# A change to a kernel

A Trainium2 kernel in Tile. Each change is traced through the code before it is run; then its result is given, and at the end why.

## The inputs

From the reference program:

~~~python
D_MODEL = 1024
BATCH = 1
SEQ = 1024
DEPTH = 2
GRID_W = 64
CTX_LEN = 256
HEAD_DIM = 64
A_Q_HEADS = 4
A_KV_HEADS = 2
B_Q_HEADS = 4
B_KV_HEADS = 2
WINDOW = 128
Q_BLOCK = 128
LRU_WIDTH = 512
LRU_BLOCKS = 8
CONV_W = 4
CONV_LEFT = CONV_W // 2
LRU_C = 8.0
D_FF = 4 * D_MODEL
ROPE_BASE = 10000.0
EPS = 1e-6
NEG_INF = -1e30
A_Q = A_Q_HEADS * HEAD_DIM
A_KV = A_KV_HEADS * HEAD_DIM
B_Q = B_Q_HEADS * HEAD_DIM
B_KV = B_KV_HEADS * HEAD_DIM
IN_WIDTHS = (A_Q, A_KV, A_KV, B_Q, B_KV, B_KV, LRU_WIDTH, LRU_WIDTH)
IN_WIDTH = sum(IN_WIDTHS)
MIX_WIDTH = A_Q + B_Q + LRU_WIDTH
kernel_name = 'hybrid_headgroup_diffusion_block'
_drawn_inputs = setup_inputs
def setup_inputs(seed: int = 0) -> dict:
    key = jax.random.key(seed)
    ks = jax.random.split(key, 24)
    def nrm(k, shape, scale):
        return jax.random.normal(k, shape, jnp.float32) * scale
    def gain(k, shape):
        return 1.0 + 0.05 * jax.random.normal(k, shape, jnp.float32)
    hb = LRU_WIDTH // LRU_BLOCKS
    s = jax.random.uniform(ks[19], (DEPTH, 2, LRU_WIDTH), jnp.float32, 0.9, 0.999) ** (1.0 / LRU_C)
    return {
        'x': nrm(ks[0], (BATCH, SEQ, D_MODEL), 1.0),
        'c': nrm(ks[1], (BATCH, D_MODEL), 1.0),
        'ctx': nrm(ks[2], (BATCH, CTX_LEN, D_MODEL), 1.0),
        'c_ctx': nrm(ks[3], (D_MODEL,), 1.0),
        'w_mod': nrm(ks[4], (DEPTH, D_MODEL, 6 * D_MODEL), 0.5 * D_MODEL ** -0.5),
        'b_mod': nrm(ks[5], (DEPTH, 6 * D_MODEL), 0.01),
        'g_pre_mix': gain(ks[6], (DEPTH, D_MODEL)),
        'g_post_mix': gain(ks[7], (DEPTH, D_MODEL)),
        'g_pre_mlp': gain(ks[8], (DEPTH, D_MODEL)),
        'g_post_mlp': gain(ks[9], (DEPTH, D_MODEL)),
        'w_in': nrm(ks[10], (DEPTH, D_MODEL, IN_WIDTH), D_MODEL ** -0.5),
        'g_q_a': gain(ks[11], (DEPTH, HEAD_DIM)),
        'g_k_a': gain(ks[12], (DEPTH, HEAD_DIM)),
        'sink_b': nrm(ks[13], (DEPTH, B_Q_HEADS), 0.5),
        'conv_w': nrm(ks[14], (DEPTH, CONV_W, LRU_WIDTH), CONV_W ** -0.5),
        'conv_b': nrm(ks[15], (DEPTH, LRU_WIDTH), 0.01),
        'lru_w_a': nrm(ks[16], (DEPTH, 2, LRU_BLOCKS, hb, hb), hb ** -0.5),
        'lru_b_a': nrm(ks[17], (DEPTH, 2, LRU_WIDTH), 0.01),
        'lru_w_i': nrm(ks[18], (DEPTH, 2, LRU_BLOCKS, hb, hb), hb ** -0.5),
        'lru_b_i': nrm(ks[20], (DEPTH, 2, LRU_WIDTH), 0.01),
        'lru_lambda': jnp.log(s) - jnp.log1p(-s),
        'w_out': nrm(ks[21], (DEPTH, MIX_WIDTH, D_MODEL), MIX_WIDTH ** -0.5),
        'w_mlp_in': nrm(ks[22], (DEPTH, D_MODEL, D_FF), D_MODEL ** -0.5),
        'w_mlp_out': nrm(ks[23], (DEPTH, D_FF, D_MODEL), D_FF ** -0.5),
    }
def setup_inputs(seed=0):
    import zlib
    import numpy as np
    out = dict(_drawn_inputs(seed))
    spreads = {}
    factors = {'g_post_mix': 2.797,
     'g_post_mlp': 2.69,
     'g_q_a': 8.0,
     'g_k_a': 8.0,
     'sink_b': 64.0,
     'conv_b': 3.991,
     'lru_b_a': 39.116,
     'lru_b_i': 8.0}
    for name, (base, spread) in spreads.items():
        noise = np.random.default_rng([zlib.crc32(name.encode()), seed]).standard_normal(out[name].shape)
        drawn = base * np.exp(spread * noise) if base else spread * noise
        out[name] = __import__('jax').numpy.asarray(drawn.astype(out[name].dtype))
    for name, factor in factors.items():
        out[name] = (out[name] * factor).astype(out[name].dtype)
    return out
~~~

## The kernel

This version passes the check below. Parts that the changes do not touch are left out, as marked.

~~~python
from contextlib import ExitStack
import numpy as np
import concourse.bass as bass
import concourse.tile as tile
from concourse import mybir
from concourse._compat import with_exitstack
F32 = mybir.dt.float32
F32R = mybir.dt.float32r
AF = mybir.ActivationFunctionType
ALU = mybir.AluOpType
AX = mybir.AxisListType
PSUM = bass.MemoryType.PSUM
DRAM = bass.MemoryType.DRAM
P = 128
DM = 1024
SEQ = 1024
CTX = 256
DEPTH = 2
KD = DM // P
DFF = 4096
NFF = DFF // P
GRID_W = 64
HD = 64
ROPE_BASE = 10000.0
EPS = 1e-6
NEG = -1e30
LN_HALF = float(np.log(0.5))
J = 6
QKC = ((2, "ka", True, 1), (6, "kb", False, 0), (0, "a0", True, 0), (1, "a1", True, 0),
       (4, "b0", False, 0), (5, "b1", False, 0))
XGR = (8, 9, 12, 10, 13, 11, 14, 15)
AHEAD = {"in": 2, "v": 2, "out": 2, "w1": 1, "w2": 1}
LO_DVE = ("in", "v")
SQ_POOL = (2, 5, 7)
PRE_POOL = (2, 4, 6)
TOK = (512, 512, 256)
CT = 2
XR0, GR0 = 8, 12
SHUF = [(i + 16) % 32 for i in range(32)]
@with_exitstack
def tile_hybrid_backbone(ctx: ExitStack, tc: tile.TileContext, x, ctxt, cc, w_mod, b_mod, gains,
# ... lines 42 to 44 left out
    const = ctx.enter_context(tc.tile_pool(name="const", bufs=1))
    dram = ctx.enter_context(tc.tile_pool(name="scratch", bufs=1, space=DRAM))
    upool = ctx.enter_context(tc.tile_pool(name="u", bufs=48))
    cpool = ctx.enter_context(tc.tile_pool(name="c", bufs=24))
    ppool = ctx.enter_context(tc.tile_pool(name="p", bufs=19))
    rawp = ctx.enter_context(tc.tile_pool(name="raw", bufs=3))
    wsp = ctx.enter_context(tc.tile_pool(name="wsp", bufs=3))
    small = ctx.enter_context(tc.tile_pool(name="small", bufs=2))
    ps_mm = ctx.enter_context(tc.tile_pool(name="ps_mm", bufs=3, space=PSUM))
    ps_sc = ctx.enter_context(tc.tile_pool(name="ps_sc", bufs=4, space=PSUM))
    ps_pv = ctx.enter_context(tc.tile_pool(name="ps_pv", bufs=1, space=PSUM))
    vec = nc.vector
# ... lines 57 to 62 left out
    def act(out, in_, func, **kw):
        want = tset.get(func)
        if want is not None and want != win["set"]:
            ld = nc.scalar.preload_act_table_set(want)
            for i in win["ins"]:
                tc.add_manual_dep(ld.ins, i.name, nosync, reason="table set")
            win.update(set=want, load=ld.ins, ins=[])
        r = nc.scalar.activation(out, in_, func, **kw)
        if want is not None:
            tc.add_manual_dep(r.ins, win["load"].name, nosync, reason="table set")
            win["ins"].append(r.ins)
        return r
    def weave(*pairs):
        live = [[g, rate, 0.0] for g, rate in pairs]
        while live:
            it = min(live, key=lambda v: v[2])
            it[2] += 1.0 / it[1]
            try:
                next(it[0])
            except StopIteration:
                live.remove(it)
                continue
            yield
    def chain(*gens):
        for g in gens:
            yield from g
    def run(g):
        for _ in g:
            pass
    def f(ap):
        return ap.bitcast(F32)
    def utile(tt, dt=F32, name="ut"):
        if tt == CT:
            return cpool.tile([P, CTX], dt, tag="c", name=name + "c")
        return upool.tile([P, 512], dt, tag="u", name=name)
    def ptile(n=512, dt=F32, name="pt"):
        return ppool.tile([P, n], dt, tag="p", name=name)
    def mmtile(n=512, name="mmt"):
        return ps_mm.tile([P, n], F32, tag="mm", name=name)
    def sctile(n=512, name="sct"):
        return ps_sc.tile([P, n], F32, tag="sc", name=name)
    def load_const(src, shape, name):
        t = const.tile(shape, F32, name=name)
        nc.sync.dma_start(out=t, in_=src)
        return t
# ... lines 108 to 110 left out
    def x_in(tt, k):
        if tt == CT:
            return ctxt[:, k, :]
        return x[:, k, 512 * tt:512 * tt + 512]
    def start_x(tt):
        xt0[tt] = [utile(tt, name="xt") for k in range(KD)]
        for k in range(KD):
            nc.sync.dma_start(out=xt0[tt][k], in_=x_in(tt, k))
# ... lines 119 to 130 left out
    kc = const.tile([P, 3], F32, name="kc")
# ... lines 132 to 135 left out
    mean_sb = const.tile([P, P], F32, name="mean_sb")
    vec.memset(mean_sb, 1.0 / DM)
    ones_sb = const.tile([P, HD], F32, name="ones_sb")
    vec.memset(ones_sb, 1.0)
    scol = const.tile([P, KD, 32], F32, name="scol")
    gp.memset(scol, 0.0)
    csig = const.tile([P, KD, 2], F32, name="csig")
# ... lines 143 to 146 left out
    sp = const.tile([P, 6, nl], F32, name="sp")
# ... lines 148 to 155 left out
    for _ in range(4):
# ... lines 157 to 167 left out
    nsp = const.tile([P, DEPTH, 2, 4], F32, name="nsp")
    vec.scalar_tensor_tensor(th, ser, 2.0, th, ALU.mult, ALU.add)
    vec.tensor_scalar(nsp.rearrange("p a b c -> p (a b c)"), th, -4.0, None, ALU.mult)
    def rstd_of(ps, n):
        l = ptile(n, name="rl")
        act(l, ps, AF.Ln, bias=c_eps)
        y0 = ptile(n, name="ry0")
        act(y0, l, AF.Exp, scale=-0.5)
        vec.scalar_tensor_tensor(l, ps, EPS, y0, ALU.add, ALU.mult)
        vec.scalar_tensor_tensor(l, l, -0.5, y0, ALU.mult, ALU.mult)
        vec.scalar_tensor_tensor(y0, l, 1.5, y0, ALU.add, ALU.mult)
        return y0
    def sum_squares(tiles, n, res):
        acc = [None, None]
        for k, t in enumerate(tiles):
            s = ptile(n, name="sq")
            act(s, t, AF.Square)
            i = 1 if k in SQ_POOL else 0
            if acc[i] is None:
                acc[i] = s
            else:
                (gp if i else vec).tensor_tensor(acc[i], acc[i], s, ALU.add)
            yield
        if acc[1] is not None:
            vec.tensor_tensor(acc[0], acc[0], acc[1], ALU.add)
        ps = mmtile(n, "ssq")
        mm(ps, mean_sb, acc[0], start=True, stop=True)
        res.append(rstd_of(ps, n))
        yield
    for tt in (2, 0):
        rs0[tt] = []
        run(sum_squares(xt0[tt], TOK[tt], rs0[tt]))
    lrubh = const.tile([P, DEPTH, 2, 2, 4], F32, name="lrubh")
    gp.tensor_scalar(lrubh, lrub_sb, 0.5, None, ALU.mult)
    sink8 = const.tile([P, DEPTH, 4], F32, name="sink8")
    gp.tensor_scalar(sink8, sink_sb, 8.0, None, ALU.mult)
    idr_sb = const.tile([P, P], F32R, name="idr_sb")
    vec.tensor_copy(idr_sb, id_sb)
    mc = const.tile([P, 4, P], F32R, name="mc")
    gp.memset(f(mc), 0.0)
    mods = [const.tile([P, 48, 2], F32, name=f"mods{l}") for l in range(DEPTH)]
    def mod_block(l, b, early=False):
        pg = mmtile(256, "pg")
        for hf in range(2):
            if early:
                raws = [upool.tile([P, 2, 256], F32, tag="u", name="rawe") for _ in range(2)]
                for i, r in enumerate(raws):
                    nc.sync.dma_start(out=r, in_=w_mod[l, b, hf, :, 2 * i:2 * i + 2, :])
                cols = [raws[k // 2][:, k % 2, :] for k in range(4)]
            else:
                raw = rawp.tile([P, 4, 256], F32, tag="raw", name="rawm")
                nc.sync.dma_start(out=raw, in_=w_mod[l, b, hf])
                cols = [raw[:, k, :] for k in range(4)]
            for k in range(4):
                mm(pg[32 * k:32 * k + 32, :], scol[:, 4 * hf + k, :], cols[k],
                   start=(hf == 0), stop=(hf == 1), skip_group_check=True)
        mod_finish()
        rs = small.tile([P, 256], F32, tag="rs", name="rs")
        act(rs, pg, AF.Copy)
        modp.append((l, b, rs))
    modp = []
    def mod_finish():
        while modp:
            l, b, rs = modp.pop()
            pt = mmtile(4, "ptm")
            for i in range(2):
                mm(pt[:, 2 * i:2 * i + 2], rs[:, P * i:P * i + P], sel_sb, start=True, stop=True,
                   skip_group_check=True)
            vec.tensor_tensor(mods[l][:, 2 * b:2 * b + 2, :], pt.rearrange("p (a b) -> p a b", a=2),
                              bm_sb[:, l, 2 * b:2 * b + 2, :], ALU.add)
    coef = [const.tile([P, 4, KD, 2], F32, name=f"coef{l}") for l in range(DEPTH)]
    def make_coef(l, j, k0=0, k1=KD):
        which, gi, plus = ((1, 0, 1.0), (2, 1, 0.0), (4, 2, 1.0), (5, 3, 0.0))[j]
        for s in range(2):
            vec.scalar_tensor_tensor(coef[l][:, j, k0:k1, s], mods[l][:, 8 * which + k0:8 * which + k1, s], plus,
                                     g_sb[:, l, gi, k0:k1], ALU.add, ALU.mult)
    def co(l, j, k, tt):
        s = 1 if tt == CT else 0
        return coef[l][:, j, k, s:s + 1]
    def shift(l, which, k, tt):
        s = 1 if tt == CT else 0
        return mods[l][:, 8 * which + k, s:s + 1]
    xs = [[dram.tile([P, TOK[tt]], F32, name=f"xs{tt}_{k}") for k in range(KD)] for tt in range(3)]
    plan = []
    for l in range(DEPTH):
        plan += [("in", l, c, 0) for c, *_ in QKC]
        plan += [("in", l, c, 0) for c in XGR]
        plan += [("v", l, 0, 0), ("v", l, 1, 0)]
        plan += [("in", l, c, 1) for c, *_ in QKC]
        plan += [("out", l, n, g) for g in range(2) for n in range(KD)]
        seq = list(range(NFF)) + list(range(J)) * (2 if l < DEPTH - 1 else 1)
        for i in range(len(seq) + 1):
# ... lines 260 to 265 left out
    def issue_w():
        if wq["next"] >= len(plan):
            return
        kind, l, i, _ = key = plan[wq["next"]]
# ... lines 270 to 272 left out
        raw = rawp.tile(shape, F32, tag="raw", name="raw")
        wq["dma"] = nc.sync.dma_start(out=raw, in_=src).ins
        hi = wsp.tile(shape, F32R, tag="hi", name="whi")
        act(hi, raw, AF.Copy)
        lo = wsp.tile(shape, F32R, tag="lo", name="wlo")
        (vec if kind in LO_DVE else gp).tensor_tensor(lo, raw, f(hi), ALU.subtract)
        wt[key] = (hi, lo)
    def weight(*key):
        ahead = plan.index(key) + AHEAD[key[0]]
        while wq["next"] <= min(ahead, len(plan) - 1):
            issue_w()
        return wt.pop(key)
    def late(dma):
        if wq["dma"] is not None:
            tc.add_manual_dep(dma.ins, wq["dma"].name, nosync, reason="behind the weights")
    def dense(ps, w, xin):
        hi, lo = w
        n = len(xin)
        for k in range(n):
            xh, xl = xin[k]
            mm(ps, hi[:, k, :], xh, start=(k == 0), stop=False)
            mm(ps, hi[:, k, :], xl, start=False, stop=False)
            mm(ps, lo[:, k, :], xh, start=False, stop=(k == n - 1))
    def prenorm(l, j, which, tt, xt, dst, rstd=None):
        n = TOK[tt]
        if rstd is None:
            rstd = []
            yield from sum_squares(xt, n, rstd)
        rstd = rstd[0]
        h = dst[tt] = []
        for k in range(KD):
            hi = utile(tt, F32R, "hhi")
            lo = utile(tt, F32R, "hlo")
            if k in PRE_POOL:
                gp.tensor_tensor(xt[k], xt[k], rstd, ALU.mult)
                act(xt[k], xt[k], AF.Identity, scale=co(l, j, k, tt), bias=shift(l, which, k, tt))
                act(hi, xt[k], AF.Copy)
                gp.tensor_tensor(lo, xt[k], f(hi), ALU.subtract)
            else:
                vec.scalar_tensor_tensor(xt[k], xt[k], co(l, j, k, tt), rstd, ALU.mult, ALU.mult)
                act(hi, xt[k], AF.Identity, bias=shift(l, which, k, tt))
                vec.scalar_tensor_tensor(lo, xt[k], shift(l, which, k, tt), f(hi), ALU.add, ALU.subtract)
            h.append((hi, lo))
            yield
    def postnorm(l, j, tt, y, src, dst):
        n = TOK[tt]
        rstd = []
        yield from sum_squares(y, n, rstd)
        rstd = rstd[0]
        for k in range(KD):
            xr = ptile(n, name="xres")
            late(nc.sync.dma_start(out=xr, in_=src(tt, k)))
            gp.tensor_tensor(y[k], y[k], rstd, ALU.mult)
            vec.scalar_tensor_tensor(y[k], y[k], co(l, j, k, tt), xr, ALU.mult, ALU.add)
            if dst is not None:
                nc.sync.dma_start(out=dst(tt, k), in_=y[k])
            yield
    def x_scr(tt, k):
        return xs[tt][k]
    def x_out(tt, k):
        return out[:, k, 512 * tt:512 * tt + 512]
# ... lines 334 to 343 left out
        run(pg)
    def first_chain():
        start_x(1)
        yield
        yield from prenorm(0, 0, 0, 1, xt0[1], H)
    chain_last = first_chain()
    for l in range(DEPTH):
        wc = l < DEPTH - 1
        order = (2, 0, 1)
        outs = order if wc else (0, 1)
        first = (0,)
        last = (2, 1) if wc else (1,)
        qd = {(nm, tt): dram.tile([P, TOK[tt]], F32, name=f"q{nm}_{l}_{tt}")
              for nm in ("a0", "a1", "ka", "b0", "b1", "kb", "f0", "f1", "f2", "f3", "f4", "f5", "f6", "f7") for tt in range(3)}
        modq = list(range(8, 24)) if l == 0 else []
        pend = []
        def flush(q):
            while q:
                q.pop(0)()
        def inproj(chunk, tts, evac, rnd=0):
            w = weight("in", l, chunk, rnd)
            for tt in tts:
                ps = mmtile(TOK[tt], "zin")
                dense(ps, w, H[tt])
                rest = evac(tt, ps)
                flush(pend)
                if rest is not None:
                    pend.append(rest)
                yield
            if modq:
                mod_block(0, modq.pop(0))
        XR, XC, HS, GR = {}, {}, {}, {}
        def lru(c):
            w = [conv_sb[:, l, c, j:j + 1] for j in range(4)]
            cb = conv_sb[:, l, c, 4:5]
            graw = ptile(name="graw").rearrange("p (g j) -> p g j", g=4)
# ... lines 380 to 387 left out
            for tt in order:
# ... lines 389 to 401 left out
                    vec.scalar_tensor_tensor(o[:, n - 1:n], p[:, 0:1], w[3], o[:, n - 1:n], ALU.mult, ALU.add)
                XC[c, tt] = o
                xh = utile(tt, F32R, "xh")
                act(xh, o, AF.Copy)
                xl = utile(tt, F32R, "xl")
                gp.tensor_tensor(xl, o, f(xh), ALU.subtract)
                xsplit[tt] = (xh, xl)
                yield
            for d in range(2):
                tts = (2, 0, 1) if d == 0 else (2, 1, 0)
                sc = nsp[:, l, d, c:c + 1]
                st1 = {}
                for tt in tts:
                    n = TOK[tt]
                    xh, xl = xsplit[tt]
                    res = []
# ... lines 418 to 427 left out
                    t = ptile(n, name="lt")
                    act(t, r, AF.Tanh, scale=sc, bias=sc)
                    vec.scalar_tensor_tensor(i, i, 1.0, XC[c, tt], ALU.add, ALU.mult)
                    st1[tt] = (r, i, t)
                    yield
                if d == 1:
                    for tt in outs:
                        act(GR[c, tt], GR[c, tt], AF.Gelu_apprx_tanh)
                    yield
                sq = {}
                for tt in tts:
                    a, u, t = st1[tt]
                    act(a, a, AF.Exp, scale=sc, bias=sc)
                    q = sq[tt] = ptile(TOK[tt], name="a2")
                    gp.tensor_tensor(q, a, a, ALU.mult)
                    vec.scalar_tensor_tensor(t, q, 1.0, t, ALU.add, ALU.mult)
                    yield
                st = 0.0
                for tt in tts:
                    n = TOK[tt]
                    a, u, t = st1[tt]
                    q = sq[tt]
                    act(t, t, AF.Ln, scale=-1.0, bias=c_tiny)
                    act(t, t, AF.Exp, scale=0.5, bias=c_half)
# ... lines 452 to 463 left out
                            gp.tensor_tensor(hs, hs, h, ALU.add)
                            gp.tensor_tensor(hs, hs, GR[c, tt], ALU.mult)
                            nc.sync.dma_start(out=qd[f"f{4 + c}", tt], in_=hs)
                    yield
        def qk_evac(nm, norm, gcol):
            def go(tt, ps):
                n = TOK[tt]
                zc = ptile(n, name="zc")
                act(zc, ps, AF.Copy)
                def rest():
                    if norm:
                        sq = ptile(n, name="zsq")
                        act(sq, zc, AF.Square)
                        pn = sctile(n, "zn")
                        mm(pn, blk_sb, sq, start=True, stop=True)
                        rstd = rstd_of(pn, n)
                        vec.scalar_tensor_tensor(zc, zc, gqk_sb[:, l, gcol:gcol + 1], rstd, ALU.mult, ALU.mult)
                    if tt != CT:
                        sh = ptile(n, name="zsh")
                        vec.stream_shuffle(sh, zc, SHUF)
                        tb = ptile(n, name="tcos")
                        late(nc.sync.dma_start(out=tb, in_=cos[:, 512 * tt:512 * tt + 512]))
                        gp.tensor_tensor(zc, zc, tb, ALU.mult)
                        tb = ptile(n, name="tsin")
                        late(nc.sync.dma_start(out=tb, in_=sin[:, 512 * tt:512 * tt + 512]))
                        gp.tensor_tensor(sh, sh, tb, ALU.mult)
                        vec.tensor_tensor(zc, zc, sh, ALU.add)
                    nc.sync.dma_start(out=qd[nm, tt], in_=zc)
                return rest
            return go
        def xr_evac(c):
            def go(tt, ps):
                t = utile(tt, name="xr")
                act(t, ps, AF.Copy)
                XR[c, tt] = t
            return go
        def gr_evac(c):
            def go(tt, ps):
                t = ptile(TOK[tt], name="gl")
                act(t, ps, AF.Copy)
                GR[c, tt] = t
            return go
        def qk_proj(tts, rnd, which):
            for i in which:
                chunk, nm, norm, gcol = QKC[i]
                yield from inproj(chunk, [t for t in tts if nm[0] == "k" or t in outs],
                                  qk_evac(nm, norm, gcol), rnd)
            flush(pend)
        def xg_proj(chunks):
            for c in chunks:
                if c < GR0:
                    yield from inproj(c, order, xr_evac(c - XR0))
                else:
                    yield from inproj(c, outs, gr_evac(c - GR0))
        V = {}
        def v_proj():
            wv = [weight("v", l, hf, 0) for hf in range(2)]
            for tt in order:
                for s in range(0, TOK[tt], 256):
                    vt = upool.tile([P, 2, 256], F32, tag="u", name="vt")
                    for i in range(2):
                        o = s + P * i
                        ps = mmtile(256, "vps")
                        for k in range(KD):
                            whi, wlo = wv[k // 4]
                            hh, hl = H[tt][k]
                            mm(ps, hh[:, o:o + P], whi[:, k % 4, :], start=(k == 0), stop=False)
                            mm(ps, hh[:, o:o + P], wlo[:, k % 4, :], start=False, stop=False)
                            mm(ps, hl[:, o:o + P], whi[:, k % 4, :], start=False, stop=(k == KD - 1))
                        act(vt[:, i, :], ps, AF.Copy)
                        V[tt, o // P] = vt[:, i, :]
                        yield
        feat = {tt: [None] * 8 for tt in outs}
        def split(tt, t, eng):
            hi = utile(tt, F32R, "fhi")
            act(hi, t, AF.Copy)
            lo = utile(tt, F32R, "flo")
            eng.tensor_tensor(lo, t, f(hi), ALU.subtract)
            return hi, lo
        KS = {}
        def kstacks(br):
            for tt in order:
                n = TOK[tt]
                kf = ptile(n, name="kf")
                nc.sync.dma_start(out=kf, in_=qd["k" + br, tt])
                for g in range(2):
                    own = slice(64 * g, 64 * g + 64)
                    oth = slice(64 - 64 * g, 128 - 64 * g)
                    kh = utile(tt, F32R, "kh")
                    kl = utile(tt, F32R, "kl")
                    vec.tensor_copy(kh[own], kf[own])
                    act(kh[oth], kf[own], AF.Copy)
                    vec.tensor_tensor(kl[0:64], kf[own], f(kh[own]), ALU.subtract)
                    gp.memset(f(kl[64:65]), -1.0)
                    KS[br, g, tt] = kh, kl
                    yield
        def attend_prep(tt, g, br, slot, res):
            n = TOK[tt]
            nq = n // P
# ... lines 563 to 565 left out
            QS, QM = [], []
# ... lines 567 to 573 left out
                act(qm[0:64], qf[own], AF.Copy)
                QS.append(qs)
                QM.append(qm)
            yield
            local = sinkd and tt != CT
            ktiles = (CT,) if tt == CT else order
            nm = 2 if local else len(ktiles) + (1 if sinkd else 0)
            mx = small.tile([P, 2, 4, 4], F32, tag="mx", name="mx")
            for qc in range(nq):
                for h in range(2):
                    qcol = QS[h][:, P * qc:P * qc + P]
                    sk = sink8[:, l, 2 * g + h:2 * g + h + 1]
                    if local:
                        i = 4 * tt + qc
                        lo_b, hi_b = max(i - 1, 0), min(i + 2, 8)
                        w = P * (hi_b - lo_b)
                        ps = mmtile(w, "mxb")
                        b = lo_b
                        while b < hi_b:
                            kt = b // 4
# ... lines 594 to 599 left out
                        m0 = P * (lo_b - (i - 1))
                        vec.tensor_tensor_reduce(jk, ps, mask_sb[:, m0:m0 + w], 1.0, sk, ALU.add,
                                                 ALU.max, mx[:, h, qc, 0:1])
                        ps = mmtile(CTX, "mxc")
                        mm(ps, qcol, KS[br, g, CT][0], start=True, stop=True)
                        vec.tensor_reduce(mx[:, h, qc, 1:2], ps, AX.X, ALU.max)
                    else:
                        for j, kt in enumerate(ktiles):
                            ps = mmtile(TOK[kt], "mxa")
                            mm(ps, qcol, KS[br, g, kt][0], start=True, stop=True)
                            vec.tensor_reduce(mx[:, h, qc, j:j + 1], ps, AX.X, ALU.max)
                        if sinkd:
                            vec.tensor_copy(mx[:, h, qc, nm - 1:nm], sk)
                yield
            for h in range(2):
                o = 64 * slot + 32 * h
                vec.tensor_reduce(mc[:, 0:nq, o:o + 1].rearrange("p a b -> p (a b)"),
# ... lines 617 to 622 left out
                o = 64 * slot + 32 * h
                act(QM[h][64:65, :], pm[o:o + 1, :], AF.Copy)
            res.append((QS, QM))
            yield
        def attend_units(tt, g, br, res, spill):
            QS, QM = res[0]
            n = TOK[tt]
# ... lines 630 to 641 left out
            pv = ps_pv.tile([P, n], F32, tag="pv", name="pv")
            pacc = [None, None]
            prob = {}
            def scores(ui):
                kt, j, q0, q1 = units[ui]
                w = q1 - q0
                kh, kl = KS[br, g, kt]
                for h in range(2):
                    ps = sctile(w, "sc")
                    mm(ps, kh[:, P * j:P * j + P], QS[h][:, q0:q1], start=True, stop=False)
                    mm(ps, kl[0:65, P * j:P * j + P], QM[h][0:65, q0:q1], start=False, stop=True)
                    pt = ptile(w, name="prob")
                    act(pt, ps, AF.Exp, scale=0.125)
                    if local and kt != CT:
                        b = 4 * kt + j
                        for qb, step in ((b - 1, 1), (b + 1, -1)):
                            o = P * (qb - 4 * tt) - q0
                            if 0 <= o < w:
                                gp.affine_select(pt[:, o:o + P], pt[:, o:o + P], pattern=[[step, P]],
                                                 compare_op=ALU.is_ge, fill=0.0, base=0,
                                                 channel_multiplier=-step)
                    prob[ui, h] = pt
            def values(ui):
                kt, j, q0, q1 = units[ui]
                vcol = (0 if br == "a" else P) + HD * g
                for h in range(2):
                    pt = prob.pop((ui, h))
                    mm(pv[64 * h:64 * h + 64, q0:q1], V[kt, j][:, vcol:vcol + HD], pt,
                       start=(ui == 0), stop=(ui == len(units) - 1), skip_group_check=True)
                    if ui == 0:
                        pacc[h] = pt
                    else:
                        (gp if h == 0 else vec).tensor_tensor(pacc[h][:, q0:q1], pacc[h][:, q0:q1], pt,
                                                              ALU.add)
            scores(0)
            yield
            for ui in range(len(units)):
                if ui + 1 < len(units):
                    scores(ui + 1)
                if ui == 1:
                    flush(afin)
                values(ui)
                yield
            flush(afin)
            pvs = ptile(n, name="pvs")
            act(pvs, pv, AF.Copy)
# ... lines 688 to 711 left out
        afin = []
        preps = {}
        slots = {}
        def prep_gen(job):
            slots[job] = len(slots) % 2
            preps[job] = []
            yield from attend_prep(*job, slots[job], preps[job])
        def attention(jobs, nxt=None, keep=()):
            for i, job in enumerate(jobs):
                if job not in preps:
                    yield from prep_gen(job)
                follow = jobs[i + 1] if i + 1 < len(jobs) else nxt
                u = attend_units(*job, preps[job], job not in keep)
                if follow is not None:
                    yield from weave((u, 2), (prep_gen(follow), 1))
                else:
                    yield from u
            if nxt is None:
                flush(afin)
        H2 = {}
        def out_proj(grp, gi):
            for tt in grp:
                for c in (4, 5, 6, 7, 0, 1, 2, 3):
                    if feat[tt][c] is None:
                        t = ptile(TOK[tt], name="fc")
                        nc.sync.dma_start(out=t, in_=qd[f"f{c}", tt])
                        feat[tt][c] = split(tt, t, gp if c % 2 else vec)
                        yield
            Y[gi] = {tt: [] for tt in grp}
            for nchunk in range(KD):
                w = weight("out", l, nchunk, gi)
                for tt in grp:
                    ps = mmtile(TOK[tt], "yps")
                    dense(ps, w, feat[tt])
                    y = utile(tt, name="y")
                    act(y, ps, AF.Copy)
                    Y[gi][tt].append(y)
                    yield
        def mid_chain(grp, gi):
            for tt in grp:
                src = x_in if l == 0 else x_scr
                yield from postnorm(l, 1, tt, Y[gi][tt], src, x_scr)
                yield from prenorm(l, 2, 3, tt, Y[gi][tt], H2)
        Y = {}
        run(weave((qk_proj((2, 0), 0, range(6)), 1), (chain_last, 2)))
        run(xg_proj(XGR[0:3]))
        for c in range(3):
            run(weave((lru(c), 3), (xg_proj(XGR[3 + 2 * c:5 + 2 * c]), 1)))
        jf = [(tt, g, br) for br in "ab" for tt in outs if tt != 1 for g in range(2)]
        jl = [(1, g, br) for br in "ba" for g in range(2)]
        def tail_proj():
            yield from v_proj()
            yield from qk_proj((1,), 1, (0, 1))
            yield from kstacks("a")
        run(weave((lru(3), 2), (tail_proj(), 1)))
        def b_proj():
            yield from kstacks("b")
            yield from qk_proj((1,), 1, range(2, 6))
        run(weave((attention(jf, jl[0]), 3), (b_proj(), 1)))
        while modq:
            mod_block(0, modq.pop(0))
        mod_finish()
        if l == 0:
            for j in range(1, 4):
                make_coef(0, j)
        def last_part():
            yield from weave((attention(jl[:2], jl[2]), 1), (kstacks("a"), 1))
            yield from attention(jl[2:], None, jl[-1:])
            yield from out_proj(last, 1)
        run(weave((last_part(), 1), (chain(out_proj(first, 0), mid_chain(first, 0)), 1)))
        chain_mid = mid_chain(last, 1)
        ACC = {tt: [None] * KD for tt in outs}
        modq1 = list(range(24)) if l == 0 else []
        def mlp1(tt, w):
            n = TOK[tt]
            ps = mmtile(n, "m1")
            dense(ps, w, H2[tt])
            r = ptile(n, name="relu")
            act(r, ps, AF.Relu)
            gp.tensor_tensor(r, r, r, ALU.mult)
            hi = ptile(n, F32R, "h1hi")
            act(hi, r, AF.Copy)
            lo = ptile(n, F32R, "h1lo")
            vec.tensor_tensor(lo, r, f(hi), ALU.subtract)
            return hi, lo
# ... lines 797 to 812 left out
        def end_chain(tts, l=l, wc=wc, ACC=ACC, Hn=Hn):
            for tt in tts:
                yield from postnorm(l, 3, tt, ACC[tt], x_scr, x_scr if wc else x_out)
                if wc:
                    yield from prenorm(l + 1, 0, 0, tt, ACC[tt], Hn)
        allt = first + last
        steps = [(j, j, 0, True) for j in range(J)]
        steps += [(j, j, tt, tt == allt[0]) for j in range(J, NFF) for tt in allt]
        nfirst = len(steps)
        for i, tt in enumerate(last):
            steps += [(j, NFF + J * i + j, tt, True) for j in range(J)]
        def mlp():
            W1, W2 = None, None
            done = None
            for i in range(len(steps) + 1):
                if i < len(steps):
                    j, idx, tt, fresh = steps[i]
                    if fresh:
                        W1 = weight("w1", l, j, idx)
                    h1 = mlp1(tt, W1)
                if done is not None:
                    pj, pidx, ptt, pfresh, ph1 = done
                    if pfresh:
                        W2 = weight("w2", l, pj, pidx)
                    mlp2(ptt, ph1, W2)
                    if modq1 and pfresh:
                        mod_block(1, modq1.pop(0))
                        if not modq1:
                            mod_finish()
                            for jj in range(4):
                                make_coef(1, jj)
                yield i
                if i < len(steps):
                    done = (j, idx, tt, fresh, h1)
        g = mlp()
        npre = J
        def take(gen, count):
            for _ in range(count):
                try:
                    next(gen)
                except StopIteration:
                    return
                yield
        run(weave((take(g, npre), 1), (chain_mid, 6)))
        run(take(g, nfirst + 1 - npre))
        side = end_chain(first)
        for tt in last[:-1]:
            run(weave((take(g, J), 1), (side, 6)))
            side = end_chain((tt,))
        run(weave((g, 1), (side, 6)))
        chain_last = end_chain(last[-1:])
        if not wc:
            run(chain_last)
        H = Hn
def _pack(inp):
    A = np.ascontiguousarray
    def feat_major(a):
        return A(a.T.reshape(KD, P, -1).transpose(1, 0, 2))
    def vec_cols(a):
        return a.reshape(DEPTH, -1, P).transpose(2, 0, 1)
# ... lines 873 to 928 left out
_ORDER = ["x", "ctxt", "cc", "w_mod", "b_mod", "gains", "w_in", "w_v", "gqk", "sink", "conv", "lruw",
          "lrub", "lam", "w_out", "w1", "w2", "cos", "sin", "bmask", "ident", "blk", "sel"]
def kernel(**inputs):
# ... lines 932 to 936 left out
    for name in _ORDER:
        a = arrs[name]
        feeds[f"in_{name}"] = a
        args.append(nc.dram_tensor(f"in_{name}", a.shape, F32, kind="ExternalInput").ap())
    o = nc.dram_tensor("out_0", (P, KD, SEQ), F32, kind="ExternalOutput").ap()
# ... lines 942 to 947 left out
~~~

## The check

Each version is built for the chip and then run in the instruction-level simulator with its race detector on. The run must end, and the outputs must be finite and agree with the reference within bounds. A version can fail by a data race, a semaphore race, a deadlock, NaN or inf, wrong values, a read of memory that it has not written, or a refusal by the build. The simulator fills memory that was never written with NaN and refuses most reads of bytes that still belong to an earlier tile. Tile gives a tile its slot at its first write; tiles of one tag take their slots in the order in which the code first writes them, while other ready work may be reordered; a deadlock over slots is found when the kernel is built.

## Change 1, to the kernel above

~~~diff
--- before.py
+++ after.py
@@ -30,9 +30,11 @@
        (4, "b0", False, 0), (5, "b1", False, 0))
 XGR = (8, 9, 12, 10, 13, 11, 14, 15)
 AHEAD = {"in": 2, "v": 2, "out": 2, "w1": 1, "w2": 1}
-LO_DVE = ("in", "v")
+LO_DVE = ("v",)
+HI_DVE = ("in", "v")
 SQ_POOL = (2, 5, 7)
 PRE_POOL = (2, 4, 6)
+PREP, R1, R2, R3, R4, R5, R6, R7, R8 = 1.0, 1.0, 1.0, 1.0, 0.5, 0.6, 1.0, 1.0, 1.0
 TOK = (512, 512, 256)
 CT = 2
 XR0, GR0 = 8, 12
@@ -76,13 +78,13 @@
         live = [[g, rate, 0.0] for g, rate in pairs]
         while live:
             it = min(live, key=lambda v: v[2])
-            it[2] += 1.0 / it[1]
             try:
-                next(it[0])
+                cost = next(it[0])
             except StopIteration:
                 live.remove(it)
                 continue
-            yield
+            it[2] += cost / it[1]
+            yield cost
     def chain(*gens):
         for g in gens:
             yield from g
@@ -187,13 +189,13 @@
                 acc[i] = s
             else:
                 (gp if i else vec).tensor_tensor(acc[i], acc[i], s, ALU.add)
-            yield
+            yield n / 800
         if acc[1] is not None:
             vec.tensor_tensor(acc[0], acc[0], acc[1], ALU.add)
         ps = mmtile(n, "ssq")
         mm(ps, mean_sb, acc[0], start=True, stop=True)
         res.append(rstd_of(ps, n))
-        yield
+        yield n / 170
     for tt in (2, 0):
         rs0[tt] = []
         run(sum_squares(xt0[tt], TOK[tt], rs0[tt]))
@@ -250,10 +252,11 @@
     xs = [[dram.tile([P, TOK[tt]], F32, name=f"xs{tt}_{k}") for k in range(KD)] for tt in range(3)]
     plan = []
     for l in range(DEPTH):
-        plan += [("in", l, c, 0) for c, *_ in QKC]
+        plan += [("in", l, c, 0) for c, *_ in QKC[:4]]
         plan += [("in", l, c, 0) for c in XGR]
         plan += [("v", l, 0, 0), ("v", l, 1, 0)]
-        plan += [("in", l, c, 1) for c, *_ in QKC]
+        plan += [("in", l, QKC[i][0], 1) for i in (0, 1, 4, 5)]
+        plan += [("in", l, QKC[i][0], 2) for i in (2, 3, 4, 5)]
         plan += [("out", l, n, g) for g in range(2) for n in range(KD)]
         seq = list(range(NFF)) + list(range(J)) * (2 if l < DEPTH - 1 else 1)
         for i in range(len(seq) + 1):
@@ -273,7 +276,10 @@
         raw = rawp.tile(shape, F32, tag="raw", name="raw")
         wq["dma"] = nc.sync.dma_start(out=raw, in_=src).ins
         hi = wsp.tile(shape, F32R, tag="hi", name="whi")
-        act(hi, raw, AF.Copy)
+        if kind in HI_DVE:
+            vec.tensor_copy(hi, raw)
+        else:
+            act(hi, raw, AF.Copy)
         lo = wsp.tile(shape, F32R, tag="lo", name="wlo")
         (vec if kind in LO_DVE else gp).tensor_tensor(lo, raw, f(hi), ALU.subtract)
         wt[key] = (hi, lo)
@@ -313,7 +319,7 @@
                 act(hi, xt[k], AF.Identity, bias=shift(l, which, k, tt))
                 vec.scalar_tensor_tensor(lo, xt[k], shift(l, which, k, tt), f(hi), ALU.add, ALU.subtract)
             h.append((hi, lo))
-            yield
+            yield n / 400
     def postnorm(l, j, tt, y, src, dst):
         n = TOK[tt]
         rstd = []
@@ -326,7 +332,7 @@
             vec.scalar_tensor_tensor(y[k], y[k], co(l, j, k, tt), xr, ALU.mult, ALU.add)
             if dst is not None:
                 nc.sync.dma_start(out=dst(tt, k), in_=y[k])
-            yield
+            yield n / 400
     def x_scr(tt, k):
         return xs[tt][k]
     def x_out(tt, k):
@@ -344,7 +350,7 @@
         run(pg)
     def first_chain():
         start_x(1)
-        yield
+        yield 0.1
         yield from prenorm(0, 0, 0, 1, xt0[1], H)
     chain_last = first_chain()
     for l in range(DEPTH):
@@ -369,11 +375,11 @@
                 flush(pend)
                 if rest is not None:
                     pend.append(rest)
-                yield
+                yield TOK[tt] / 100
             if modq:
                 mod_block(0, modq.pop(0))
         XR, XC, HS, GR = {}, {}, {}, {}
-        def lru(c):
+        def lru(c, whole=False):
             w = [conv_sb[:, l, c, j:j + 1] for j in range(4)]
             cb = conv_sb[:, l, c, 4:5]
             graw = ptile(name="graw").rearrange("p (g j) -> p g j", g=4)
@@ -402,16 +408,16 @@
                     vec.scalar_tensor_tensor(o[:, n - 1:n], p[:, 0:1], w[3], o[:, n - 1:n], ALU.mult, ALU.add)
                 XC[c, tt] = o
                 xh = utile(tt, F32R, "xh")
-                act(xh, o, AF.Copy)
+                vec.tensor_copy(xh, o)
                 xl = utile(tt, F32R, "xl")
                 gp.tensor_tensor(xl, o, f(xh), ALU.subtract)
                 xsplit[tt] = (xh, xl)
-                yield
+                yield TOK[tt] / 180
+            dirs = ((2, 0, 1), (2, 1, 0))
+            st1 = {}
             for d in range(2):
-                tts = (2, 0, 1) if d == 0 else (2, 1, 0)
                 sc = nsp[:, l, d, c:c + 1]
-                st1 = {}
-                for tt in tts:
+                for tt in dirs[d]:
                     n = TOK[tt]
                     xh, xl = xsplit[tt]
                     res = []
@@ -428,24 +434,25 @@
                     t = ptile(n, name="lt")
                     act(t, r, AF.Tanh, scale=sc, bias=sc)
                     vec.scalar_tensor_tensor(i, i, 1.0, XC[c, tt], ALU.add, ALU.mult)
-                    st1[tt] = (r, i, t)
-                    yield
+                    st1[d, tt] = (r, i, t)
+                    if not whole:
+                        yield n / 256
                 if d == 1:
                     for tt in outs:
                         act(GR[c, tt], GR[c, tt], AF.Gelu_apprx_tanh)
-                    yield
+                yield 5.0 if whole else 1.5
                 sq = {}
-                for tt in tts:
-                    a, u, t = st1[tt]
+                for tt in dirs[d]:
+                    a, u, t = st1[d, tt]
                     act(a, a, AF.Exp, scale=sc, bias=sc)
                     q = sq[tt] = ptile(TOK[tt], name="a2")
                     gp.tensor_tensor(q, a, a, ALU.mult)
                     vec.scalar_tensor_tensor(t, q, 1.0, t, ALU.add, ALU.mult)
-                    yield
+                    yield TOK[tt] / 400
                 st = 0.0
-                for tt in tts:
+                for tt in dirs[d]:
                     n = TOK[tt]
-                    a, u, t = st1[tt]
+                    a, u, t = st1[d, tt]
                     q = sq[tt]
                     act(t, t, AF.Ln, scale=-1.0, bias=c_tiny)
                     act(t, t, AF.Exp, scale=0.5, bias=c_half)
@@ -464,7 +471,12 @@
                             gp.tensor_tensor(hs, hs, h, ALU.add)
                             gp.tensor_tensor(hs, hs, GR[c, tt], ALU.mult)
                             nc.sync.dma_start(out=qd[f"f{4 + c}", tt], in_=hs)
-                    yield
+                    yield n / 220
+        def lru_all(cs):
+            for c in cs:
+                while (c, 1) not in XR or (c, outs[-1]) not in GR:
+                    yield 0.5
+                yield from lru(c, c == 3)
         def qk_evac(nm, norm, gcol):
             def go(tt, ps):
                 n = TOK[tt]
@@ -473,7 +485,7 @@
                 def rest():
                     if norm:
                         sq = ptile(n, name="zsq")
-                        act(sq, zc, AF.Square)
+                        vec.tensor_tensor(sq, zc, zc, ALU.mult)
                         pn = sctile(n, "zn")
                         mm(pn, blk_sb, sq, start=True, stop=True)
                         rstd = rstd_of(pn, n)
@@ -494,7 +506,7 @@
         def xr_evac(c):
             def go(tt, ps):
                 t = utile(tt, name="xr")
-                act(t, ps, AF.Copy)
+                vec.tensor_copy(t, ps)
                 XR[c, tt] = t
             return go
         def gr_evac(c):
@@ -532,7 +544,7 @@
                             mm(ps, hl[:, o:o + P], whi[:, k % 4, :], start=False, stop=(k == KD - 1))
                         act(vt[:, i, :], ps, AF.Copy)
                         V[tt, o // P] = vt[:, i, :]
-                        yield
+                        yield 2.56
         feat = {tt: [None] * 8 for tt in outs}
         def split(tt, t, eng):
             hi = utile(tt, F32R, "fhi")
@@ -556,7 +568,7 @@
                     vec.tensor_tensor(kl[0:64], kf[own], f(kh[own]), ALU.subtract)
                     gp.memset(f(kl[64:65]), -1.0)
                     KS[br, g, tt] = kh, kl
-                    yield
+                    yield TOK[tt] / 400
         def attend_prep(tt, g, br, slot, res):
             n = TOK[tt]
             nq = n // P
@@ -574,7 +586,7 @@
                 act(qm[0:64], qf[own], AF.Copy)
                 QS.append(qs)
                 QM.append(qm)
-            yield
+            yield 2.5
             local = sinkd and tt != CT
             ktiles = (CT,) if tt == CT else order
             nm = 2 if local else len(ktiles) + (1 if sinkd else 0)
@@ -587,7 +599,7 @@
                         i = 4 * tt + qc
                         lo_b, hi_b = max(i - 1, 0), min(i + 2, 8)
                         w = P * (hi_b - lo_b)
-                        ps = mmtile(w, "mxb")
+                        ps = sctile(w, "mxb")
                         b = lo_b
                         while b < hi_b:
                             kt = b // 4
@@ -600,17 +612,19 @@
                         m0 = P * (lo_b - (i - 1))
                         vec.tensor_tensor_reduce(jk, ps, mask_sb[:, m0:m0 + w], 1.0, sk, ALU.add,
                                                  ALU.max, mx[:, h, qc, 0:1])
-                        ps = mmtile(CTX, "mxc")
+                        yield w / 640
+                        ps = sctile(CTX, "mxc")
                         mm(ps, qcol, KS[br, g, CT][0], start=True, stop=True)
                         vec.tensor_reduce(mx[:, h, qc, 1:2], ps, AX.X, ALU.max)
+                        yield 0.4
                     else:
                         for j, kt in enumerate(ktiles):
-                            ps = mmtile(TOK[kt], "mxa")
+                            ps = sctile(TOK[kt], "mxa")
                             mm(ps, qcol, KS[br, g, kt][0], start=True, stop=True)
                             vec.tensor_reduce(mx[:, h, qc, j:j + 1], ps, AX.X, ALU.max)
+                            yield TOK[kt] / 720
                         if sinkd:
                             vec.tensor_copy(mx[:, h, qc, nm - 1:nm], sk)
-                yield
             for h in range(2):
                 o = 64 * slot + 32 * h
                 vec.tensor_reduce(mc[:, 0:nq, o:o + 1].rearrange("p a b -> p (a b)"),
@@ -623,7 +637,7 @@
                 o = 64 * slot + 32 * h
                 act(QM[h][64:65, :], pm[o:o + 1, :], AF.Copy)
             res.append((QS, QM))
-            yield
+            yield 1.5
         def attend_units(tt, g, br, res, spill):
             QS, QM = res[0]
             n = TOK[tt]
@@ -674,14 +688,15 @@
                         (gp if h == 0 else vec).tensor_tensor(pacc[h][:, q0:q1], pacc[h][:, q0:q1], pt,
                                                               ALU.add)
             scores(0)
-            yield
+            yield 1.0
             for ui in range(len(units)):
                 if ui + 1 < len(units):
                     scores(ui + 1)
+                    yield 1.0
                 if ui == 1:
                     flush(afin)
                 values(ui)
-                yield
+                yield 1.0
             flush(afin)
             pvs = ptile(n, name="pvs")
             act(pvs, pv, AF.Copy)
@@ -723,7 +738,7 @@
                 follow = jobs[i + 1] if i + 1 < len(jobs) else nxt
                 u = attend_units(*job, preps[job], job not in keep)
                 if follow is not None:
-                    yield from weave((u, 2), (prep_gen(follow), 1))
+                    yield from weave((u, 1), (prep_gen(follow), PREP))
                 else:
                     yield from u
             if nxt is None:
@@ -736,7 +751,7 @@
                         t = ptile(TOK[tt], name="fc")
                         nc.sync.dma_start(out=t, in_=qd[f"f{c}", tt])
                         feat[tt][c] = split(tt, t, gp if c % 2 else vec)
-                        yield
+                        yield 0.8
             Y[gi] = {tt: [] for tt in grp}
             for nchunk in range(KD):
                 w = weight("out", l, nchunk, gi)
@@ -746,28 +761,28 @@
                     y = utile(tt, name="y")
                     act(y, ps, AF.Copy)
                     Y[gi][tt].append(y)
-                    yield
+                    yield TOK[tt] / 100
         def mid_chain(grp, gi):
             for tt in grp:
                 src = x_in if l == 0 else x_scr
                 yield from postnorm(l, 1, tt, Y[gi][tt], src, x_scr)
                 yield from prenorm(l, 2, 3, tt, Y[gi][tt], H2)
         Y = {}
-        run(weave((qk_proj((2, 0), 0, range(6)), 1), (chain_last, 2)))
+        run(weave((qk_proj((2, 0), 0, range(4)), 1), (chain_last, R1)))
         run(xg_proj(XGR[0:3]))
-        for c in range(3):
-            run(weave((lru(c), 3), (xg_proj(XGR[3 + 2 * c:5 + 2 * c]), 1)))
         jf = [(tt, g, br) for br in "ab" for tt in outs if tt != 1 for g in range(2)]
         jl = [(1, g, br) for br in "ba" for g in range(2)]
         def tail_proj():
+            yield from xg_proj(XGR[3:])
             yield from v_proj()
             yield from qk_proj((1,), 1, (0, 1))
-            yield from kstacks("a")
-        run(weave((lru(3), 2), (tail_proj(), 1)))
+            yield from weave((qk_proj((2, 0), 1, (4, 5)), 1), (chain(kstacks("a"), prep_gen(jf[0])), 1))
+        run(weave((lru_all(range(3)), 1), (tail_proj(), R2)))
         def b_proj():
+            yield from qk_proj((1,), 2, (2, 3))
             yield from kstacks("b")
-            yield from qk_proj((1,), 1, range(2, 6))
-        run(weave((attention(jf, jl[0]), 3), (b_proj(), 1)))
+            yield from qk_proj((1,), 2, (4, 5))
+        run(weave((attention(jf, jl[0]), 1), (b_proj(), R4), (lru_all((3,)), R3)))
         while modq:
             mod_block(0, modq.pop(0))
         mod_finish()
@@ -778,7 +793,7 @@
             yield from weave((attention(jl[:2], jl[2]), 1), (kstacks("a"), 1))
             yield from attention(jl[2:], None, jl[-1:])
             yield from out_proj(last, 1)
-        run(weave((last_part(), 1), (chain(out_proj(first, 0), mid_chain(first, 0)), 1)))
+        run(weave((last_part(), 1), (chain(out_proj(first, 0), mid_chain(first, 0)), R5)))
         chain_mid = mid_chain(last, 1)
         ACC = {tt: [None] * KD for tt in outs}
         modq1 = list(range(24)) if l == 0 else []
@@ -841,7 +856,7 @@
                             mod_finish()
                             for jj in range(4):
                                 make_coef(1, jj)
-                yield i
+                yield TOK[steps[min(i, len(steps) - 1)][2]] / 50
                 if i < len(steps):
                     done = (j, idx, tt, fresh, h1)
         g = mlp()
@@ -849,17 +864,16 @@
         def take(gen, count):
             for _ in range(count):
                 try:
-                    next(gen)
+                    yield next(gen)
                 except StopIteration:
                     return
-                yield
-        run(weave((take(g, npre), 1), (chain_mid, 6)))
+        run(weave((take(g, npre), 1), (chain_mid, R6)))
         run(take(g, nfirst + 1 - npre))
         side = end_chain(first)
         for tt in last[:-1]:
-            run(weave((take(g, J), 1), (side, 6)))
+            run(weave((take(g, J), 1), (side, R7)))
             side = end_chain((tt,))
-        run(weave((g, 1), (side, 6)))
+        run(weave((g, 1), (side, R8)))
         chain_last = end_chain(last[-1:])
         if not wc:
             run(chain_last)
~~~

### Trace

1. The hunks in order.
- Constants: `LO_DVE` shrinks, `HI_DVE` and the rates appear.
- `weave`: charges the cost that a generator yields.
- `sum_squares`, `prenorm`, `postnorm`, `first_chain`, `inproj`, `v_proj`, `kstacks`, `out_proj`, `mlp` and `take`: yields get values.
- `plan`: rounds 0, 1 and 2 of "in".
- `issue_w`: `hi` by VectorE for "in" and "v" (tags raw, hi, lo).
- `lru`: `xh` by VectorE, `st1` keyed by `(d, tt)`, `whole` drops yields, `dirs` replaces `tts`.
- `lru_all`: new, polls `XR` and `GR`.
- `qk_evac`: the square on VectorE. `xr_evac`: copy on VectorE.
- `attend_prep`: the max scores move from tag mm to tag sc, with more yields.
- `attend_units` and `attention`: an extra yield and new rates.
- Phases: lru 0 to 2 beside `tail_proj`, lru 3 beside attention; the b0 and b1 projections for tt 2 and 0 move later, and `prep_gen(jf[0])` moves earlier.

2. Does `it[2] += cost / it[1]` meet a None? Every printed bare `yield` in the woven generators gained a number, and `weave` itself now does `yield cost`. `take` yields `next(gen)`, and `chain` passes values on. The stretch before `run(pg)` is left out, so its generators are not judged. Nothing printed yields None into a weave.

3. Are weight keys and plan in step? Per layer the plan holds round 0 of QKC[0..3], XGR, two "v", round 1 of indices 0, 1, 4, 5, and round 2 of 2, 3, 4, 5. The calls are `qk_proj((2, 0), 0, range(4))`, `xg_proj(XGR[0:3])`, `xg_proj(XGR[3:])`, `v_proj`, `qk_proj((1,), 1, (0, 1))`, `qk_proj((2, 0), 1, (4, 5))`, then round 2 of `(2, 3)` and `(4, 5)`. Only one generator asks for weights in each of these weaves, so the order equals the plan. With AHEAD 2 at "in", a key being used plus two ahead fill the three wsp slots, and `plan.index` finds distinct keys. This closes.

4. Are operands legal? `vec.tensor_copy(hi, raw)` writes F32R from SBUF, the form that `vec.tensor_copy(idr_sb, id_sb)` already has. `vec.tensor_copy(t, ps)` reads one PSUM tensor on VectorE, which the Trainium skill's PSUM page permits. `gp.tensor_tensor(lo, raw, f(hi), ALU.subtract)` now serves "in" and has SBUF operands only, as GpSimd needs. The square reads `zc` twice from SBUF at the same partition. The values are the same products and the same rounding split `hi + lo`.

5. Is every scratch tensor written before it is read?
- `kstacks("a")` reads `qd["ka", 1]`. It starts after `qk_proj((1,), 1, (0, 1))`, whose closing `flush(pend)` emits the last store.
- `prep_gen(jf[0])` reads a q tensor of branch a, tt 2 in layer 0 and tt 0 in layer 1. Indices 2 and 3 in round 0 wrote both.
- Branch b jobs on tt 2 and 0 read b0 and b1, stored by round 1 before the attention weave.
- `kstacks("b")` reads kb: round 0 for tt 2 and 0, round 1 index 1 for tt 1.

6. Does attention reach branch b before `kstacks("b")`? b_proj costs 2 × 5.12, then 6.4, then 10.24, at rate 0.5: KS b is complete at about 33 and all is done at about 54. In layer 1 job 1 costs about 20 for its units and 18 for the woven prep, so the prep of the first b job begins near 38. That margin is small but positive. The prep of `jl[0]` comes with the last job, past 54, and reads b0 at tt 1 after its store. Layer 0 has more jobs before each point. Closed by the arithmetic.

7. Does `lru_all` spin for ever? `(c, 1) not in XR or (c, outs[-1]) not in GR` yields 0.5, so the other generator advances; tail_proj sets all of them first. lru 3 starts after that weave, with both present. `tts` was removed; lines of the scan loop are left out, so a leftover use there cannot be checked.

8. Do the u slots (48) suffice? In the second weave `H` holds 32. At lru(1): XR2 and XR3 4, XC 2, xsplit 4, perhaps HS 2, so 44. The first V tiles come at tail cost 56 to 76; lru(1)'s last gate reads of xsplit come near 66, so V fits. At KS a in layer 0 the sum is 32 + V 5 + XR3 2 + lru(2) 8 = 47, and KS needs 8 more. A blocked KS tile waits for xsplit or `H[0]`. Those are freed by gate matmuls and by the b0/b1 dense matmuls, which take no u slot and do not read KS. The c pool behaves alike: the ctx Q tiles may wait for `H[2]`, freed by the b1 dense. Ready work may be reordered, so this is a stall and not a cycle as far as printed.

9. u in the attention weave, layer 1: H[1] 16, V 5, KS a 8, two jobs' Q 8, lru(3) 8 = 45. The gates of d = 1 run at lru cost 7.1 + 5 + 3.2 + 5.8 = 21, because `whole` emits them together. KS b enters u after 23, when XC and xsplit are past their last read: 16 + 5 + 16 + 8 + 2 = 47, within 48.

10. Do the p slots (19) lock? In lru(1) GR1, GR2 and GR3 may hold up to 9, `st1` 9 and `sq` 3: more than 19. The blocked write would be a GR copy or a `sq`. Each completed `sq` lets the scan loop of its tile run; the printed part of that loop works in place on `t`, and frees without a new p slot, though part is left out. In the attention weave `st1` 9, GR3 3, pacc 2 and two probs make 16. `values(ui)` frees a prob without needing one, and a norm needs zc, l and y0: 19. The `afin` remains are partly left out, so a lock there is not excluded; this is the tightest place.

11. Does tag sc lock now that prep, attention scores and `zn` share four banks? A prep bank is released by its `tensor_reduce`, which needs only `mx`, or `jk` for the local form. A score bank waits for a prob slot, freed by earlier `values`. Each releases without a later sc tile; tag mm is relieved by the same move.

12. Does the max pass still seed the right slot? `slots[job] = len(slots) % 2` counts jobs in order of prep; `jf[0]` only moves earlier and alternation stays. `mc` columns of slot 0 are rewritten when the third job is prepared, after the first job's transposes; Tile orders these.

13. Forecast. Data flow, keys and operands close; races are ordered by Tile. The riskiest new accesses are the p slots of lru(3) beside attention and the KS and Q slots near 48, closed by freeing work that needs no slot of the same tag. No certain fault appears. A pass is expected, with a slot deadlock at the build as the main alternative.

Verdict before the run: it passes the check (chance of passing: 66 in 100).

### Result

The version deadlocked.

~~~text
DeadlockException: Deadlock detected!
Tile whi_3916 (needed by I-3917, InstActivation from kernel.py::72) is waiting for a slot of tag 'hi' of pool 'wsp' (bufs=3); all of that tag's slots are held by whi_3263, whi_3442, whi_3817.
Tile zsq_3473 (needed by I-3474, InstTensorTensor from kernel.py::488) is waiting for a slot of tag 'p' of pool 'p' (bufs=19); all of that tag's slots are held by gate0_3371, gate0_3387, gate0_3402, gate1_3378, gate1_3393, gate1_3408, ghi_3298, gl_2202, gl_2242, gl_2284, glo_3300, lt_3380, lt_3395, lt_3410, prob_3432, prob_3438, pvs_3426, zc_3292, zc_3471.
Tile raw_5288 (needed by I-5289, InstDMACopy from kernel.py::277) is waiting for a slot of tag 'raw' (without tag= or offset=, a tile's tag is its name) of pool 'raw' (bufs=3); all of that tag's slots are held by raw_3914, raw_5069, raw_5179.
If the tiles on a line above must be live at the same time, raise bufs= for their tag or give some of them another tag.
  line 956, in kernel: with tile.TileContext(nc, schedule_with_timeline_sim=True) as tc:
~~~

## Trying a fix

Step 10 called the p slots beside attention the tightest place, but its 16 was short. The `p` line's 19 holders are `st1`'s nine (three `gate0`, three `gate1`, three `lt`), three `gl`, `ghi` and `glo`, two `prob`, `pvs` and two `zc`. `inproj` wrote a second `zc`, then flushed the first one's `rest`, which needs `zsq_3473`. The nine await `a2` tiles, which `yield 5.0 if whole else 1.5` places after it. The probs become `pacc`, and `pvs` likely waits in `afin`. The `hi` and `raw` waits are likely consequences. Even with `zsq` placed, `l` and `y0` would raise the need to 21. For lru 3, no other generator may write between gates and scans. The pauses at the exponentials and scans risk the same slip. More `bufs` would spend SBUF that is nearly full.

~~~diff
--- before.py
+++ after.py
@@ -417,4 +417,6 @@
             st1 = {}
             for d in range(2):
+                if whole:
+                    flush(pend)
                 sc = nsp[:, l, d, c:c + 1]
                 for tt in dirs[d]:
@@ -441,5 +443,6 @@
                     for tt in outs:
                         act(GR[c, tt], GR[c, tt], AF.Gelu_apprx_tanh)
-                yield 5.0 if whole else 1.5
+                if not whole:
+                    yield 1.5
                 sq = {}
                 for tt in dirs[d]:
@@ -449,5 +452,6 @@
                     gp.tensor_tensor(q, a, a, ALU.mult)
                     vec.scalar_tensor_tensor(t, q, 1.0, t, ALU.add, ALU.mult)
-                    yield TOK[tt] / 400
+                    if not whole:
+                        yield TOK[tt] / 400
                 st = 0.0
                 for tt in dirs[d]:
@@ -472,5 +476,8 @@
                             gp.tensor_tensor(hs, hs, GR[c, tt], ALU.mult)
                             nc.sync.dma_start(out=qd[f"f{4 + c}", tt], in_=hs)
-                    yield n / 220
+                    if not whole:
+                        yield n / 220
+                if whole:
+                    yield 5.0
         def lru_all(cs):
             for c in cs:
~~~

Each direction of lru 3 now runs from gates to scans without a foreign p tile between, and the pending norm is emitted first. At its first `a2` the count is 9 + 3 + 2 + `pacc` 2 + `pvs` 1 + 1 = 18. Between directions only five lru tiles remain, so a norm fits. Both directions end before `kstacks("b")`, which eases tag u. The left-out scan and `afin` lines may need another slot, and a later deadlock may have been hidden. Chance of passing: 66 in 100.

The patched version produced NaN or inf.

~~~text
NonfiniteError: qf3_0_0_604 has 65536 nan elements, 100%
~~~

### A second try, on top of the first

The first fault is gone: the build ends, and one that it hid now shows. `qf3_0_0` is `qd` of f3, layer 0, tt 0; its 65536 elements are the whole tile, so it was likely read unwritten. The last job of `jf`, `(0, 1, "b")`, likely stores it from its `afin` entry. `nxt` is `jl[0]`, so `attention` ends without flushing. The entry waits for `ui == 1` in `last_part`, while `out_proj(first, 0)` beside it loads f3 as its eighth tile, at 7 × 0.8 / `R5` = 9.3. That flush needs cost 4 from the units, about as much from the woven prep, and 6.4 from `kstacks("a")`: about 14. The new costs let the load come first. A repair must put the store before that load, whatever the rates. `attention(jl[2:], None, ...)` already flushes before `out_proj(last, 1)`.

~~~diff
--- before.py
+++ after.py
@@ -791,4 +791,5 @@
             yield from qk_proj((1,), 2, (4, 5))
         run(weave((attention(jf, jl[0]), 1), (b_proj(), R4), (lru_all((3,)), R3)))
+        flush(afin)
         while modq:
             mod_block(0, modq.pop(0))
~~~

All f tensors of tt 0 are now stored before `out_proj(first, 0)` loads them, in both layers, and Tile orders the load behind the store. The later flush at `ui == 1` finds an empty list, and `pvs` is released sooner, so tag p gains room. The left-out body of the `afin` entry should depend only on its finished job. Another read that the new rates moved ahead of its write would still fail, but the printed phases show none. Chance of passing: 85 in 100.

The patched version passed the check.

The run confirms that the last tile's store came too late; the patched version was not run on a chip. That the `afin` entry makes this store was a guess at left-out lines. The patch cures both faults but gives up lru 3's yields inside each direction. No hunk was tested alone. "no other generator may write between gates and scans" overstates it: tiles that fit the 19 slots, or release themselves, could be written there.

## Why change 1 failed

Tiles of one tag are first written in code order, so a holder whose release needs a later tile of that tag can lock the pool. The printed rates caused the overlap: gates at 7.1, the next job's start near 9.4, the second projection at 10.24, the first `a2` only at 12.1. Before the change `lru(3)` ran beside `tail_proj`, with no attention units in that weave.

The second fault has another rule. Tile orders a load behind a store that is emitted before it; a load emitted first has no store to wait for. A closure kept in `afin` is emitted only when some generator flushes it. Before the change the rates alone protected f3: the flush fell in the seventh step of `last_part`, and the load was the eighth step of `out_proj`, with the two taken in turn.

On a chip. The build stops while the instructions are being ordered, so no program exists and nothing reaches a chip.

The trace in hindsight. Step 10 went wrong, although it named p as the tightest place. "a norm needs zc, l and y0: 19" counts one `zc`, but `inproj` calls `evac(tt, ps)` before `flush(pend)`, so the previous `zc` and the new one are both live. Its own sum of 16 then becomes 20, still without `pvs` and the split gate weights. Its "`values(ui)` frees a prob without needing one" is false for unit 0, because `pacc[h] = pt` keeps both probs.

Step 13's "freeing work that needs no slot of the same tag" was never tested against `st1`, whose release passes through `ptile(TOK[tt], name="a2")`. Steps 6, 8 and 9 ran timelines for KS, the q data and the u slots, but none was run for p.

Step 5 asked whether every scratch tensor is written before it is read, but listed only q and k tensors. It left out the f tensors that `out_proj` loads, so the deferred store in `afin` was never set against the new rates, and step 13's "data flow" did not close. The patched version flushes `afin` before that weave.

To carry over. When a change reweaves generators that share one tag, lay the printed costs on one time line and count the live tiles at each new request, deferred closures included. Then ask of each holder whether its release needs a later tile of that same tag. On the same time line, check that each deferred store is emitted before every load that must read what it stores.
